# A change to a kernel

A Trainium2 kernel in Tile for eight cores. Each change is traced through the code before it is run; then its result is given, and at the end why.

## The inputs

From the reference program:

~~~python
D_MODEL = 2048
BATCH = 1
SEQ = 512
DEPTH = 1
MEM_LEN = 256
HEAD_DIM = 128
N_CONV_GROUPS = 4
CONV_W = N_CONV_GROUPS * HEAD_DIM
CONV_K = 31
N_FOX_HEADS = 8
FOX_W = N_FOX_HEADS * HEAD_DIM
N_MEM_HEADS = 4
MEM_W = N_MEM_HEADS * HEAD_DIM
MIX_W = CONV_W + FOX_W + MEM_W
Q_BLOCK = 128
EPS = 1e-6
FORGET_BIAS_INIT = 2.0
SPLITS = (
    CONV_W,
    2 * CONV_W,
    3 * CONV_W,
    3 * CONV_W + FOX_W,
    3 * CONV_W + 2 * FOX_W,
    3 * CONV_W + 3 * FOX_W,
    3 * CONV_W + 3 * FOX_W + N_FOX_HEADS,
    3 * CONV_W + 4 * FOX_W + N_FOX_HEADS,
    3 * CONV_W + 4 * FOX_W + N_FOX_HEADS + MEM_W,
)
D_IN = 3 * CONV_W + 4 * FOX_W + N_FOX_HEADS + 2 * MEM_W
kernel_name = "hybrid_conformer_fox_memory_layer"
_drawn_inputs = setup_float32
def setup_float32(seed: int = 0) -> dict:
    key = jax.random.key(0)
    ks = jax.random.split(key, 16)
    n = jax.random.normal
    f32 = jnp.float32
    return {
        "x": n(ks[0], (BATCH, SEQ, D_MODEL), f32),
        "mem": n(ks[1], (BATCH, MEM_LEN, D_MODEL), f32),
        "norm_g": 1.0 + 0.05 * n(ks[2], (DEPTH, D_MODEL), f32),
        "mem_norm_g": 1.0 + 0.05 * n(ks[3], (DEPTH, D_MODEL), f32),
        "w_in": n(ks[4], (DEPTH, D_MODEL, D_IN), f32) * D_MODEL ** -0.5,
        "b_f": FORGET_BIAS_INIT + 0.1 * n(ks[5], (DEPTH, N_FOX_HEADS), f32),
        "conv_w": n(ks[6], (DEPTH, CONV_K, CONV_W), f32) * CONV_K ** -0.5,
        "conv_b": 0.02 * n(ks[7], (DEPTH, CONV_W), f32),
        "conv_ln_g": 1.0 + 0.05 * n(ks[8], (DEPTH, CONV_W), f32),
        "conv_ln_b": 0.02 * n(ks[9], (DEPTH, CONV_W), f32),
        "w_conv_pw": n(ks[10], (DEPTH, CONV_W, CONV_W), f32) * CONV_W ** -0.5,
        "w_mem_kv": n(ks[11], (DEPTH, D_MODEL, 2 * MEM_W), f32) * D_MODEL ** -0.5,
        "w_out": n(ks[12], (DEPTH, MIX_W, D_MODEL), f32) * MIX_W ** -0.5,
        "final_g": 1.0 + 0.05 * n(ks[13], (D_MODEL,), f32),
    }
def setup_float32(seed=0):
    import zlib
    import numpy as np
    out = dict(_drawn_inputs(seed))
    spreads = {}
    factors = {'norm_g': 2.746,
     'mem_norm_g': 8.0,
     'b_f': 52.72,
     'conv_b': 7.977,
     'conv_ln_g': 5.575,
     'conv_ln_b': 36.416}
    for name, (base, spread) in spreads.items():
        noise = np.random.default_rng([zlib.crc32(name.encode()), seed]).standard_normal(out[name].shape)
        drawn = base * np.exp(spread * noise) if base else spread * noise
        out[name] = __import__('jax').numpy.asarray(drawn.astype(out[name].dtype))
    for name, factor in factors.items():
        out[name] = (out[name] * factor).astype(out[name].dtype)
    return out
def setup_inputs():
    return {k: jnp.asarray(v).astype(jnp.bfloat16) for k, v in setup_float32(0).items()}
~~~

## The kernel

This version passes the check below.

~~~python
from concourse import mybir
import concourse.bass as bass
BF = mybir.dt.bfloat16
F32 = mybir.dt.float32
I32 = mybir.dt.int32
ALU = mybir.AluOpType
ACTF = mybir.ActivationFunctionType
AX = mybir.AxisListType
ET = mybir.EngineType
EPS = 1e-6
AXES = ("core_a", "core_b", "hbm")
GROUPS = [list(range(8))]
D = 2048
NEG = -1e30
QSCALE = 128.0 ** -0.5
def input_shard_spec():
    return {
        "x": (None, None, AXES),
        "mem": (None, None, AXES),
        "norm_g": (None, AXES),
        "mem_norm_g": (None, AXES),
        "conv_w": (None, None, AXES),
        "conv_b": (None, AXES),
        "w_mem_kv": (None, None, AXES),
        "w_out": (None, None, AXES),
        "final_g": (AXES,),
    }
def kernel(tc, ins, outs):
    nc = tc.nc
    out = outs[0]
    V, A, P, T, SP = nc.vector, nc.scalar, nc.gpsimd, nc.tensor, nc.sync
    SYNC = mybir.DependencyInfo(mybir.DependencyClass.Sync, mybir.DependencyReason.DATA)
    with (
        tc.sbuf_pool(name="sb", bufs=1) as sb,
        tc.sbuf_pool(name="wk", bufs=2) as wk,
        tc.psum_pool(name="pp", bufs=2) as pp,
        tc.psum_pool(name="pm", bufs=4) as pm,
        tc.psum_pool(name="pz", bufs=1) as pz,
        tc.manual_schedule(engines={ET.PE, ET.DVE, ET.Activation}),
    ):
        def st(shape, dt, name):
            return sb.tile(shape, dt, name=name, tag=name)
        def pmt(shape, dt, name):
            return pm.tile(shape, dt, name=name, tag="pm")
        xT = [st([128, 8, 512], BF, f"xT{i}") for i in range(2)]
        s_all = st([128, 8, 6], F32, "s_all")
        memT = [st([128, 8, 256], BF, f"memT{i}") for i in range(2)]
        u_all = st([128, 4, 64], BF, "u_all")
        cg_all = st([128, 4, 64], BF, "cg_all")
        kv_all = st([128, 8, 256], BF, "kv_all")
        mq_all = st([128, 8, 64], BF, "mq_all")
        yf_all = [st([128, 8, 128], BF, f"yf_all{i}") for i in range(4)]
        yc_all = st([128, 4, 8, 64], BF, "yc_all")
        ym_all = st([128, 4, 8, 64], BF, "ym_all")
        z_all = [st([128, 8, 258], BF, f"z_all{b}") for b in range(4)]
        shared = [*xT, s_all, *memT, u_all, cg_all, kv_all, mq_all, *yf_all, yc_all, ym_all, *z_all]
        xr = st([128, 4, 256], BF, "xr")
        SP.dma_start(out=xr[:], in_=ins["x"][0, :, :].rearrange("(b p) c -> p b c", p=128))
        gg = st([128, 4], BF, "gg")
        A.dma_start(out=gg[:, 0:2], in_=ins["norm_g"][0, :].rearrange("(k p) -> p k", p=128))
        mr = st([128, 2, 256], BF, "mr")
        A.dma_start(out=mr[:], in_=ins["mem"][0, :, :].rearrange("(b p) c -> p b c", p=128))
        pid = SP.partition_id()
        w_in = ins["w_in"]
        late, late2, late3 = [], [], []
        def wslice(dst, col, n):
            return SP.dma_start(out=dst, in_=w_in[0, :, bass.ds(col, n)].rearrange("(j p) c -> p j c", p=128))
        def wt(n, name):
            return st([128, 16, n], BF, name)
        w_ab, w_q, w_k, w_v = wt(128, "w_ab"), wt(128, "w_q"), wt(128, "w_k"), wt(130, "w_v")
        w_cg, w_kv, w_mq, w_fg = wt(64, "w_cg"), wt(128, "w_kv"), wt(128, "w_mq"), wt(128, "w_fg")
        w_o = wt(256, "w_o")
        w_pw = st([128, 4, 512], BF, "w_pw")
        cw = st([16, 128], BF, "cw")
        gf = st([128, 256], BF, "gf")
        bf_t = st([128, 1], BF, "bf_t")
        cb_t = st([64, 1], BF, "cb_t")
        lng = st([128, 8], BF, "lng")
        V.memset(cw[:], 0.0)
        cwf = ins["conv_w"][:].flatten()
        wslice(w_ab[:, :, 0:64], pid * 64, 64)
        wslice(w_ab[:, :, 64:128], pid * 64 + 512, 64)
        late.append(wslice(w_q[:], pid * 128 + 1536, 128))
        late.append(wslice(w_k[:], pid * 128 + 2560, 128))
        late.append(wslice(w_v[:, :, 128:129], pid + 4608, 1))
        late.append(wslice(w_v[:, :, 0:128], pid * 128 + 3584, 128))
        late.append(SP.dma_start(out=bf_t[:], in_=ins["b_f"][0:1, bass.ds(pid, 1)].to_broadcast([128, 1])))
        late2.append(SP.dma_start(out=w_kv[:], in_=ins["w_mem_kv"][0, :, :].rearrange("(j p) c -> p j c", p=128)))
        late2.append(wslice(w_cg[:], pid * 64 + 1024, 64))
        late2.append(wslice(w_mq[:], pid * 128 + 5640, 128))
        late2.append(SP.dma_start(out=w_pw[:], in_=ins["w_conv_pw"][0, :, :].rearrange("(p c) o -> p c o", c=4)))
        late3.append(wslice(w_fg[:], pid * 128 + 4616, 128))
        late3.append(SP.dma_start(out=w_o[:, 0:4, :], in_=ins["w_out"][0, 0:512, :].rearrange("(p r) c -> p r c", r=4)))
        late3.append(SP.dma_start(out=w_o[:, 4:16, :], in_=ins["w_out"][0, 512:2048, :].rearrange("(j p) c -> p j c", p=128)))
        def after(group, ev, why):
            for i in group:
                tc.add_manual_dep(i.ins, ev.ins.name, SYNC, reason=why)
        ident = st([128, 128], BF, "ident")
        P.memset(ident[:], 0.0)
        P.affine_select(out=ident[:], in_=ident[:], pattern=[[-1, 128]], compare_op=ALU.not_equal,
                        fill=1.0, base=0, channel_multiplier=1)
        P.dma_start(out=cw[0:15, :], in_=cwf[0:1920].rearrange("(j c) -> j c", c=128))
        P.dma_start(out=cw[15:16, 0:64], in_=cwf[1920:1984].rearrange("(j c) -> j c", c=64))
        P.dma_start(out=gg[:, 2:4], in_=ins["mem_norm_g"][0, :].rearrange("(k p) -> p k", p=128))
        cmask = st([128, 128], BF, "cmask")
        P.memset(cmask[:], 0.0)
        P.affine_select(out=cmask[:], in_=cmask[:], pattern=[[-1, 128]], compare_op=ALU.is_ge,
                        fill=NEG, base=0, channel_multiplier=1)
        P.dma_start(out=cb_t[:], in_=ins["conv_b"][0, :].rearrange("(c o) -> c o", o=1))
        P.dma_start(out=lng[:, 0:4], in_=ins["conv_ln_g"][0, :].rearrange("(p c) -> p c", c=4))
        P.dma_start(out=lng[:, 4:8], in_=ins["conv_ln_b"][0, :].rearrange("(p c) -> p c", c=4))
        P.dma_start(out=gf[:], in_=ins["final_g"][:].rearrange("(o c) -> o c", o=1).to_broadcast([128, 256]))
        onesf = st([128, 128], F32, "onesf")
        V.memset(onesf[:], 1.0)
        mhalf = st([128, 6], F32, "mhalf")
        V.memset(mhalf[:], -0.5)
        warm = st([128, 1], F32, "warm")
        A.activation(warm[:], onesf[:, 0:1], ACTF.Tanh)
        U2 = st([128, 544], BF, "U2")
        V.memset(U2[:], 0.0)
        ones_m = st([128, 128], BF, "ones_m")
        V.memset(ones_m[:], 1.0)
        ones32 = st([1, 512], F32, "ones32")
        V.memset(ones32[:], 1.0)
        id32 = st([128, 128], F32, "id32")
        V.tensor_copy(id32[:], ident[:])
        e2 = st([128, 64], BF, "e2")
        V.tensor_copy(e2[0:64, :], ident[0:64, 0:64])
        V.tensor_copy(e2[64:128, :], ident[64:128, 64:128])
        gT = st([128, 4], F32, "gT")
        V.tensor_copy(gT[:, 0:2], gg[:, 0:2])
        with tc.collective(replica_groups=GROUPS, shared_outs=[t[:] for t in shared], sems=len(shared)) as cc:
            sems = list(cc.sems)
            def bcast(dst, src, **kw):
                sem = sems.pop(0)
                inc = cc.remote_dma_broadcast_einops(dst, src, remote_sem=sem, **kw)
                cc.wait_inc(sem, inc, acquire=[dst])
            ROWS = dict(rearrange="R (a b) (S f) -> S (R a) b f", sizes={"a": 16, "b": 4, "f": 64})
            ssq = st([128, 6], F32, "ssq")
            sqj = st([128, 256], BF, "sqj")
            for b in range(4):
                A.activation(sqj[:], xr[:, b, :], ACTF.Square, accum_out=ssq[:, b:b + 1])
            xg = [st([128, 4, 128], BF, f"xg{kk}") for kk in range(2)]
            for kk in range(2):
                ps_t = pmt([128, 4, 128], BF, f"ps_t{kk}")
                for b in range(4):
                    T.transpose(ps_t[:, b, :], xr[:, b, kk * 128:(kk + 1) * 128], ident[:])
                V.tensor_scalar(xg[kk][:], ps_t[:], gT[:, kk:kk + 1], None, ALU.mult)
            sqk = st([128, 256], BF, "sqk")
            for b in range(2):
                ev = V.tensor_tensor_reduce(out=sqk[:], in0=mr[:, b, :], in1=mr[:, b, :], scale=1.0, scalar=0.0,
                                            op0=ALU.mult, op1=ALU.add, accum_out=ssq[:, 4 + b:5 + b])
            for kk in range(2):
                bcast(xT[kk][:], xg[kk][:].rearrange("p b f -> p (b f)"), repeat="R p f -> S p R f")
                if kk == 0:
                    bcast(s_all[:].bitcast(I32), ssq[:].bitcast(I32), repeat="R p f -> S p R f")
            after(late, ev, "x goes first")
            ps_mt = pmt([128, 2, 256], BF, "ps_mt")
            for kk in range(2):
                for b in range(2):
                    T.transpose(ps_mt[:, kk, b * 128:(b + 1) * 128], mr[:, b, kk * 128:(kk + 1) * 128], ident[:])
            ps_cw = pmt([128, 16], BF, "ps_cw")
            T.transpose(ps_cw[:], cw[:], ident[0:16, 0:16])
            cwT = st([128, 16], F32, "cwT")
            V.tensor_copy(cwT[:], ps_cw[:])
            taps = st([128, 16, 64], BF, "taps")
            V.tensor_tensor(out=taps[:], in0=e2[:].unsqueeze(1).to_broadcast([128, 16, 64]),
                            in1=cwT[:].unsqueeze(2).to_broadcast([128, 16, 64]), op=ALU.mult)
            V.tensor_copy(gT[:, 2:4], gg[:, 2:4])
            ps_wm = pmt([128, 512], F32, "ps_wm")
            for i in range(9):
                T.matmul(ps_wm[:], lhsT=ones_m[:], rhs=U2[:, 0:512], start=True, stop=True)
            rc = st([128, 6], F32, "rc")
            V.reduce_sum(rc[:], s_all[:].rearrange("p r f -> p f r"), axis=AX.X)
            V.tensor_scalar(rc[:], rc[:], 1.0 / D, EPS, ALU.mult, ALU.add)
            P.tensor_tensor(out=rc[:], in0=rc[:], in1=mhalf[:], op=ALU.pow)
            dg = st([128, 6, 128], F32, "dg")
            for b in range(6):
                V.tensor_scalar(dg[:, b, :], id32[:], rc[:, b:b + 1], None, ALU.mult)
            mg = [st([128, 256], BF, f"mg{kk}") for kk in range(2)]
            for kk in range(2):
                V.tensor_scalar(mg[kk][:], ps_mt[:, kk, :], gT[:, 2 + kk:3 + kk], None, ALU.mult)
                bcast(memT[kk][:], mg[kk][:], repeat="R p f -> S p R f")
            def mm(ps, w, src, lo, hi):
                for i in range(lo, hi):
                    kk, r = i // 8, i % 8
                    T.matmul(ps, lhsT=w[:, 2 * r + kk, :], rhs=src[kk][:, r, :], start=(i == 0), stop=(i == 15))
            def proj(w, name, lo=0, hi=16, ps=None):
                if ps is None:
                    ps = pp.tile([128, 512], F32, name=name, tag="pp")
                mm(ps[:], w, xT, lo, hi)
                return ps
            ps_ab = proj(w_ab, "ps_ab", 0, 8)
            ps_R = pmt([128, 512], F32, "ps_R")
            T.matmul(ps_R[:], lhsT=onesf[:], rhs=dg[:, 0:4, :].rearrange("p b f -> p (b f)"), start=True, stop=True)
            R = st([128, 512], F32, "R")
            A.activation(R[:], ps_R[:], ACTF.Copy)
            ps_Rm = pmt([128, 256], F32, "ps_Rm")
            T.matmul(ps_Rm[:], lhsT=onesf[:], rhs=dg[:, 4:6, :].rearrange("p b f -> p (b f)"), start=True, stop=True)
            Rm = st([128, 256], F32, "Rm")
            A.activation(Rm[:], ps_Rm[:], ACTF.Copy)
            proj(w_ab, "ps_ab", 8, 16, ps_ab)
            ab = wk.tile([128, 512], F32, name="ab", tag="g")
            V.tensor_tensor(out=ab[64:128, :], in0=ps_ab[64:128, :], in1=R[64:128, :], op=ALU.mult)
            th = wk.tile([64, 512], F32, name="th", tag="t")
            A.activation(th[:], ab[64:128, :], ACTF.Tanh, scale=0.5)
            V.tensor_tensor(out=ab[0:64, :], in0=ps_ab[0:64, :], in1=R[0:64, :], op=ALU.mult)
            V.scalar_tensor_tensor(out=U2[0:64, 30:542], in0=th[:], scalar=1.0, in1=ab[0:64, :], op0=ALU.add, op1=ALU.mult)
            V.tensor_copy(U2[64:128, 29:541], U2[0:64, 30:542])
            ps = proj(w_q, "ps_q")
            qT = st([128, 512], BF, "qT")
            V.scalar_tensor_tensor(out=qT[:], in0=ps[:], scalar=QSCALE, in1=R[:], op0=ALU.mult, op1=ALU.mult)
            ps_c = pmt([128, 256], F32, "ps_c")
            for jj in range(16):
                for h in range(2):
                    T.matmul(ps_c[h * 64:(h + 1) * 64, :], lhsT=taps[:, jj, :], rhs=U2[:, 2 * jj + h * 256:2 * jj + h * 256 + 256],
                             start=(jj == 0), stop=(jj == 15))
            cb32 = st([64, 1], F32, "cb32")
            V.tensor_copy(cb32[:], cb_t[:])
            u_c = st([64, 512], BF, "u_c")
            for h in range(2):
                ev = V.tensor_scalar(u_c[:, h * 256:(h + 1) * 256], ps_c[h * 64:(h + 1) * 64, :], 0.5, cb32[:, 0:1], ALU.mult, ALU.add)
            bcast(u_all[:], u_c[:], **ROWS)
            after(late2, ev, "u goes first")
            ps = proj(w_k, "ps_k")
            kT = st([128, 512], BF, "kT")
            V.tensor_tensor(out=kT[:], in0=ps[:], in1=R[:], op=ALU.mult)
            v_sb = st([128, 4, 128], BF, "v_sb")
            fz = st([128, 4], F32, "fz")
            bf32 = st([128, 1], F32, "bf32")
            V.tensor_copy(bf32[:], bf_t[:])
            ln32 = st([128, 8], F32, "ln32")
            V.tensor_copy(ln32[:], lng[:])
            ps_v = [pz.tile([128, 2, 129], F32, name=f"ps_v{hb}", tag=f"pz{hb}") for hb in range(2)]
            def vproj(b):
                for i in range(16):
                    kk, r = i // 8, i % 8
                    T.matmul(ps_v[b // 2][:, b % 2, :], lhsT=xT[kk][:, r, b * 128:(b + 1) * 128],
                             rhs=w_v[:, 2 * r + kk, 0:129], start=(i == 0), stop=(i == 15))
            vproj(0)
            vproj(1)
            ps_m = pmt([128, 128], F32, "ps_m")
            for c in range(4):
                T.matmul(ps_m[:, 0:64], lhsT=ones_m[:], rhs=u_all[:, c, :], start=(c == 0), stop=(c == 3))
            for b in range(2):
                A.activation(v_sb[:, b, :], ps_v[0][:, b, 0:128], ACTF.Copy, scale=rc[:, b:b + 1])
            V.tensor_tensor(out=fz[:, 0:2], in0=ps_v[0][:, :, 128], in1=rc[:, 0:2], op=ALU.mult)
            ud = st([128, 4, 64], F32, "ud")
            mu = st([128, 64], F32, "mu")
            usq = st([128, 4, 64], BF, "usq")
            V.tensor_scalar(mu[:], ps_m[:, 0:64], -1.0 / 512, None, ALU.mult)
            V.tensor_tensor(out=ud[:], in0=u_all[:], in1=mu[:].unsqueeze(1).to_broadcast([128, 4, 64]), op=ALU.add)
            V.tensor_tensor(out=usq[:], in0=ud[:], in1=ud[:], op=ALU.mult)
            vproj(2)
            vproj(3)
            for c in range(4):
                T.matmul(ps_m[:, 64:128], lhsT=ones_m[:], rhs=usq[:, c, :], start=(c == 0), stop=(c == 3))
            V.tensor_tensor(out=fz[:, 2:4], in0=ps_v[1][:, :, 128], in1=rc[:, 2:4], op=ALU.mult)
            V.tensor_scalar(fz[:], fz[:], bf32[:, 0:1], None, ALU.add)
            na = st([128, 4], F32, "na")
            V.scalar_tensor_tensor(out=na[:], in0=fz[:], scalar=-1.0, in1=fz[:], op0=ALU.mult, op1=ALU.min)
            rv = st([128, 64], F32, "rv")
            V.tensor_scalar(rv[:], ps_m[:, 64:128], 1.0 / 512, EPS, ALU.mult, ALU.add)
            ee = st([128, 4], F32, "ee")
            A.activation(ee[:], na[:], ACTF.Exp)
            ln = st([128, 4], F32, "ln")
            A.activation(ln[:], ee[:], ACTF.Ln, bias=1.0)
            A.activation(rv[:], rv[:], ACTF.Ln)
            for b in range(2, 4):
                A.activation(v_sb[:, b, :], ps_v[1][:, b - 2, 0:128], ACTF.Copy, scale=rc[:, b:b + 1])
            A.activation(rv[:], rv[:], ACTF.Exp, scale=-0.5)
            lf = st([128, 4], F32, "lf")
            V.scalar_tensor_tensor(out=lf[:], in0=fz[:], scalar=0.0, in1=ln[:], op0=ALU.min, op1=ALU.subtract)
            ps_kv = pp.tile([128, 256], F32, name="ps_kv", tag="pp")
            mm(ps_kv[:], w_kv, memT, 0, 16)
            ps_f = pmt([1, 512], F32, "ps_f")
            for b in range(4):
                T.transpose(ps_f[:, b * 128:(b + 1) * 128], lf[:, b:b + 1], id32[:])
            kv = st([128, 256], BF, "kv")
            ev = V.tensor_tensor(out=kv[:], in0=ps_kv[:], in1=Rm[:], op=ALU.mult)
            bcast(kv_all[:], kv[:], repeat="R p f -> S p R f")
            after(late3, ev, "keys go first")
            crow = st([1, 512], F32, "crow")
            V.tensor_tensor_scan(out=crow[:], data0=ones32[:], data1=ps_f[:], initial=0.0, op0=ALU.mult, op1=ALU.add)
            ps_cg = pp.tile([128, 256], F32, name="ps_cg", tag="pp")
            for i in range(16):
                kk, r = i // 8, i % 8
                for h in range(2):
                    T.matmul(ps_cg[h * 64:(h + 1) * 64, :], lhsT=w_cg[:, 2 * r + kk, :], rhs=xT[kk][:, r, h * 256:(h + 1) * 256],
                             start=(i == 0), stop=(i == 15))
            ps_b = pmt([128, 512], F32, "ps_b")
            T.matmul(ps_b[:], lhsT=onesf[0:1, :], rhs=crow[:], start=True, stop=True)
            cbc = st([128, 512], F32, "cbc")
            A.activation(cbc[:], ps_b[:], ACTF.Copy)
            cg = st([64, 512], BF, "cg")
            for h in range(2):
                V.tensor_tensor(out=cg[:, h * 256:(h + 1) * 256], in0=ps_cg[h * 64:(h + 1) * 64, :],
                                in1=R[h * 64:(h + 1) * 64, h * 256:(h + 1) * 256], op=ALU.mult)
            bcast(cg_all[:], cg[:], **ROWS)
            V.tensor_tensor(out=ud[:], in0=ud[:], in1=rv[:].unsqueeze(1).to_broadcast([128, 4, 64]), op=ALU.mult)
            V.tensor_tensor(out=ud[:], in0=ud[:], in1=ln32[:, 0:4].unsqueeze(2).to_broadcast([128, 4, 64]), op=ALU.mult)
            V.tensor_tensor(out=ud[:], in0=ud[:], in1=ln32[:, 4:8].unsqueeze(2).to_broadcast([128, 4, 64]), op=ALU.add)
            ut = st([128, 4, 64], F32, "ut")
            A.activation(ut[:], ud[:], ACTF.Tanh, scale=0.5)
            us = st([128, 4, 64], BF, "us")
            PT = st([128, 4, 512], BF, "PT")
            nm = st([128, 4], F32, "nm")
            rl = st([128, 4], F32, "rl")
            pes = [None] * 4
            def scores(qb):
                n = (qb + 1) * 128
                ps_s = pmt([128, 512], F32, f"ps_s{qb}")
                T.matmul(ps_s[:, 0:n], lhsT=qT[:, qb * 128:n], rhs=kT[:, 0:n], start=True, stop=False)
                T.matmul(ps_s[:, qb * 128:n], lhsT=ident[:], rhs=cmask[:], start=False, stop=True)
                s_sb = wk.tile([128, 512], F32, name="s_sb", tag="s_sb", bufs=4)
                V.tensor_tensor_reduce(out=s_sb[:, 0:n], in0=ps_s[:, 0:n], in1=cbc[:, 0:n], scale=1.0, scalar=-3.0e38,
                                       op0=ALU.subtract, op1=ALU.max, accum_out=nm[:, qb:qb + 1])
                V.tensor_scalar(nm[:, qb:qb + 1], nm[:, qb:qb + 1], -1.0, None, ALU.mult)
                pe = wk.tile([128, 512], BF, name="pe", tag="pe", bufs=4)
                A.activation(pe[:, 0:n], s_sb[:, 0:n], ACTF.Exp, bias=nm[:, qb:qb + 1], accum_out=rl[:, qb:qb + 1])
                pes[qb] = pe
            def normp(qb):
                n = (qb + 1) * 128
                V.reciprocal(rl[:, qb:qb + 1], rl[:, qb:qb + 1])
                V.tensor_scalar(pes[qb][:, 0:n], pes[qb][:, 0:n], rl[:, qb:qb + 1], 0.5, ALU.mult, ALU.mult)
            def probsT(qb):
                n = (qb + 1) * 128
                ps_p = pmt([128, 4, 128], BF, f"ps_p{qb}")
                for kb in range(qb + 1):
                    T.transpose(ps_p[:, kb, :], pes[qb][:, kb * 128:(kb + 1) * 128], ident[:])
                V.tensor_copy(PT[:, 0:qb + 1, qb * 128:n], ps_p[:, 0:qb + 1, :])
            def rgate(src, name):
                t = st([128, 4, 64], F32, "t" + name)
                A.activation(t[:], src, ACTF.Tanh, scale=0.5)
                s_ = st([128, 4, 64], F32, "s" + name)
                V.scalar_tensor_tensor(out=s_[:], in0=t[:], scalar=1.0, in1=src, op0=ALU.add, op1=ALU.mult)
                return s_
            ps = proj(w_mq, "ps_mq", 0, 8)
            V.scalar_tensor_tensor(out=us[:], in0=ut[:], scalar=1.0, in1=ud[:], op0=ALU.add, op1=ALU.mult)
            scores(0)
            scores(1)
            proj(w_mq, "ps_mq", 8, 16, ps)
            mq = st([128, 512], BF, "mq")
            V.tensor_tensor(out=mq[:], in0=ps[:], in1=R[:], op=ALU.mult)
            bcast(mq_all[:], mq[:], rearrange="R p (S f) -> S p R f", sizes={"f": 64})
            scores(2)
            scores(3)
            normp(0)
            normp(1)
            mv = st([128, 2, 4, 128], BF, "mv")
            ps_vt = pz.tile([128, 2, 4, 128], BF, name="ps_vt", tag="pz0")
            for mb in range(2):
                for h in range(4):
                    T.transpose(ps_vt[:, mb, h, :], kv_all[:, 4 + h, mb * 128:(mb + 1) * 128], ident[:])
            ps_w = pz.tile([128, 4, 64], F32, name="ps_w", tag="pz1")
            for co in range(4):
                for ci in range(4):
                    T.matmul(ps_w[:, co, :], lhsT=w_pw[:, ci, co::4], rhs=us[:, ci, :], start=(ci == 0), stop=(ci == 3))
            sgc = rgate(cg_all[:], "gc")
            y_c = st([128, 4, 64], BF, "y_c")
            V.scalar_tensor_tensor(out=y_c[:], in0=ps_w[:], scalar=0.25, in1=sgc[:], op0=ALU.mult, op1=ALU.mult)
            bcast(yc_all[:], y_c[:], repeat="R p c f -> S p c R f")
            A.activation(mv[:], ps_vt[:], ACTF.Copy)
            ps = proj(w_fg, "ps_fg", 0, 3)
            probsT(0)
            probsT(1)
            proj(w_fg, "ps_fg", 3, 5, ps)
            nm2 = st([128, 2], F32, "nm2")
            rl2 = st([128, 2], F32, "rl2")
            pe2 = st([128, 2, 256], BF, "pe2")
            PTm = st([128, 2, 2, 128], BF, "PTm")
            ps_ms = pmt([128, 2, 256], F32, "ps_ms")
            for h in range(4):
                t = h % 2
                T.matmul(ps_ms[t * 64:(t + 1) * 64, h // 2, :], lhsT=mq_all[:, h, :], rhs=kv_all[:, h, :], start=True, stop=True)
            V.reduce_max(nm2[:], ps_ms[:], axis=AX.X)
            V.tensor_scalar(nm2[:], nm2[:], -QSCALE, None, ALU.mult)
            for i in range(2):
                A.activation(pe2[:, i, :], ps_ms[:, i, :], ACTF.Exp, scale=QSCALE, bias=nm2[:, i:i + 1], accum_out=rl2[:, i:i + 1])
            normp(2)
            normp(3)
            proj(w_fg, "ps_fg", 5, 10, ps)
            probsT(2)
            probsT(3)
            V.reciprocal(rl2[:], rl2[:])
            for i in range(2):
                V.tensor_scalar(pe2[:, i, :], pe2[:, i, :], rl2[:, i:i + 1], 0.5, ALU.mult, ALU.mult)
            ps_mp = pmt([128, 2, 2, 128], BF, "ps_mp")
            for i in range(2):
                for mb in range(2):
                    T.transpose(ps_mp[:, mb, i, :], pe2[:, i, mb * 128:(mb + 1) * 128], ident[:])
            proj(w_fg, "ps_fg", 10, 16, ps)
            A.activation(PTm[:], ps_mp[:], ACTF.Copy)
            fg = wk.tile([128, 512], F32, name="fg", tag="g")
            ft = wk.tile([128, 512], F32, name="ft", tag="t")
            for h in range(2):
                sl = slice(h * 256, (h + 1) * 256)
                V.tensor_tensor(out=fg[:, sl], in0=ps[:, sl], in1=R[:, sl], op=ALU.mult)
                A.activation(ft[:, sl], fg[:, sl], ACTF.Tanh, scale=0.5)
            ps_o = pmt([128, 512], F32, "ps_o")
            y_f = st([128, 512], BF, "y_f")
            for qb in range(4):
                sl = slice(qb * 128, (qb + 1) * 128)
                for kb in range(qb + 1):
                    T.matmul(ps_o[:, sl], lhsT=v_sb[:, kb, :], rhs=PT[:, kb, sl], start=(kb == 0), stop=(kb == qb))
            ps_z = [pz.tile([128, 256], F32, name=f"ps_z{i}", tag=f"pz{i}") if i < 2 else
                    pp.tile([128, 256], F32, name=f"ps_z{i}", tag="pp") for i in range(4)]
            def zrow(b, src, base, first, last):
                for c in range(4):
                    T.matmul(ps_z[b][:], lhsT=src[:, c, 2 * b:2 * b + 2, :].rearrange("p r f -> p (r f)"),
                             rhs=w_o[:, base + c, :], start=(first and c == 0), stop=(last and c == 3))
            sgm = rgate(mq_all[:, 4:8, :], "gm")
            ps_om = pmt([128, 4, 64], F32, "ps_om")
            for h in range(4):
                for mb in range(2):
                    T.matmul(ps_om[:, h, :], lhsT=mv[:, mb, h, :], rhs=PTm[:, mb, h // 2, (h % 2) * 64:(h % 2) * 64 + 64],
                             start=(mb == 0), stop=(mb == 1))
            y_m = st([128, 4, 64], BF, "y_m")
            V.tensor_tensor(out=y_m[:], in0=ps_om[:], in1=sgm[:], op=ALU.mult)
            bcast(ym_all[:], y_m[:], repeat="R p c f -> S p c R f")
            zrow(0, yc_all, 0, True, False)
            zrow(1, yc_all, 0, True, False)
            zrow(2, yc_all, 0, True, False)
            for qb in range(4):
                sl = slice(qb * 128, (qb + 1) * 128)
                V.scalar_tensor_tensor(out=fg[:, sl], in0=ft[:, sl], scalar=1.0, in1=fg[:, sl], op0=ALU.add, op1=ALU.mult)
                V.tensor_tensor(out=y_f[:, sl], in0=fg[:, sl], in1=ps_o[:, sl], op=ALU.mult)
                bcast(yf_all[qb][:], y_f[:, sl], repeat="R p f -> S p R f")
            zrow(3, yc_all, 0, True, False)
            for b in range(4):
                zrow(b, ym_all, 12, False, False)
            def zfox(b):
                for r in range(8):
                    T.matmul(ps_z[b][:], lhsT=yf_all[b][:, r, :], rhs=w_o[:, 4 + r, :], start=False, stop=(r == 7))
            def zout(b):
                zf = wk.tile([128, 256], F32, name="zf", tag="zf")
                V.tensor_tensor(out=zf[:], in0=ps_z[b][:], in1=xr[:, b, :], op=ALU.add)
                zs = wk.tile([128, 258], BF, name="zs", tag="zs", bufs=4)
                zj = wk.tile([128, 256], BF, name="zj", tag="zj")
                A.activation(zj[:], zf[:], ACTF.Square, accum_out=zs[:, 256:258].bitcast(F32))
                V.tensor_tensor(out=zs[:, 0:256], in0=zf[:], in1=gf[:], op=ALU.mult)
                bcast(z_all[b][:].bitcast(I32), zs[:].bitcast(I32), repeat="R p f -> S p R f")
            for b in range(4):
                zfox(b)
                zout(b)
            for b in range(4):
                s1 = wk.tile([128, 1], F32, name="s1", tag="s1")
                V.reduce_sum(s1[:], z_all[b][:, :, 256:258].bitcast(F32).rearrange("p r o -> p (r o)"), axis=AX.X)
                V.tensor_scalar(s1[:], s1[:], 1.0 / D, EPS, ALU.mult, ALU.add)
                P.tensor_tensor(out=s1[:], in0=s1[:], in1=mhalf[:, 0:1], op=ALU.pow)
                ob = wk.tile([128, 8, 256], BF, name="ob", tag="ob", bufs=4)
                V.tensor_scalar(ob[:], z_all[b][:, :, 0:256], s1[:, 0:1], None, ALU.mult)
                SP.dma_start(out=out[0, b * 128:(b + 1) * 128, :], in_=ob[:].rearrange("p r c -> p (r c)"))
~~~

## The check

Each version is built for the chip and then run in the instruction-level simulator with its race detector on. The run must end, and the outputs must be finite and agree with the reference within bounds. A version can fail by a data race, a semaphore race, a deadlock, NaN or inf, wrong values, a read of memory that it has not written, or a refusal by the build. The simulator fills memory that was never written with NaN and refuses most reads of bytes that still belong to an earlier tile. Tile gives a tile its slot at its first write; tiles of one tag take their slots in the order in which the code first writes them, while other ready work may be reordered; a deadlock over slots is found when the kernel is built.

## Change 1, to the kernel above

~~~diff
--- before.py
+++ after.py
@@ -1,5 +1,6 @@
 from concourse import mybir
 import concourse.bass as bass
+from concourse.libnrt import PhysicalAddress, get_dma_mask_from_physical, logical_to_physical_core_id
 BF = mybir.dt.bfloat16
 F32 = mybir.dt.float32
 I32 = mybir.dt.int32
@@ -389,8 +390,19 @@
             for i in range(2):
                 for mb in range(2):
                     T.transpose(ps_mp[:, mb, i, :], pe2[:, i, mb * 128:(mb + 1) * 128], ident[:])
-            proj(w_fg, "ps_fg", 10, 16, ps)
+            sgm = rgate(mq_all[:, 4:8, :], "gm")
+            proj(w_fg, "ps_fg", 10, 13, ps)
             A.activation(PTm[:], ps_mp[:], ACTF.Copy)
+            ps_om = pmt([128, 4, 64], F32, "ps_om")
+            for h in range(4):
+                for mb in range(2):
+                    T.matmul(ps_om[:, h, :], lhsT=mv[:, mb, h, :], rhs=PTm[:, mb, h // 2, (h % 2) * 64:(h % 2) * 64 + 64],
+                             start=(mb == 0), stop=(mb == 1))
+            y_m = st([128, 4, 64], BF, "y_m")
+            V.tensor_tensor(out=y_m[:], in0=ps_om[:], in1=sgm[:], op=ALU.mult)
+            bcast(ym_all[:], y_m[:], repeat="R p c f -> S p c R f")
+            proj(w_fg, "ps_fg", 13, 16, ps)
+            A.activation(warm[:], onesf[:, 0:1], ACTF.Tanh)
             fg = wk.tile([128, 512], F32, name="fg", tag="g")
             ft = wk.tile([128, 512], F32, name="ft", tag="t")
             for h in range(2):
@@ -409,26 +421,18 @@
                 for c in range(4):
                     T.matmul(ps_z[b][:], lhsT=src[:, c, 2 * b:2 * b + 2, :].rearrange("p r f -> p (r f)"),
                              rhs=w_o[:, base + c, :], start=(first and c == 0), stop=(last and c == 3))
-            sgm = rgate(mq_all[:, 4:8, :], "gm")
-            ps_om = pmt([128, 4, 64], F32, "ps_om")
-            for h in range(4):
-                for mb in range(2):
-                    T.matmul(ps_om[:, h, :], lhsT=mv[:, mb, h, :], rhs=PTm[:, mb, h // 2, (h % 2) * 64:(h % 2) * 64 + 64],
-                             start=(mb == 0), stop=(mb == 1))
-            y_m = st([128, 4, 64], BF, "y_m")
-            V.tensor_tensor(out=y_m[:], in0=ps_om[:], in1=sgm[:], op=ALU.mult)
-            bcast(ym_all[:], y_m[:], repeat="R p c f -> S p c R f")
             zrow(0, yc_all, 0, True, False)
             zrow(1, yc_all, 0, True, False)
             zrow(2, yc_all, 0, True, False)
+            for h in range(2):
+                sl = slice(h * 256, (h + 1) * 256)
+                V.tensor_tensor(out=fg[:, sl], in0=fg[:, sl], in1=ps_o[:, sl], op=ALU.mult)
             for qb in range(4):
                 sl = slice(qb * 128, (qb + 1) * 128)
-                V.scalar_tensor_tensor(out=fg[:, sl], in0=ft[:, sl], scalar=1.0, in1=fg[:, sl], op0=ALU.add, op1=ALU.mult)
-                V.tensor_tensor(out=y_f[:, sl], in0=fg[:, sl], in1=ps_o[:, sl], op=ALU.mult)
+                V.scalar_tensor_tensor(out=y_f[:, sl], in0=ft[:, sl], scalar=1.0, in1=fg[:, sl], op0=ALU.add, op1=ALU.mult)
                 bcast(yf_all[qb][:], y_f[:, sl], repeat="R p f -> S p R f")
+            A.activation(warm[:], onesf[:, 0:1], ACTF.Sqrt)
             zrow(3, yc_all, 0, True, False)
-            for b in range(4):
-                zrow(b, ym_all, 12, False, False)
             def zfox(b):
                 for r in range(8):
                     T.matmul(ps_z[b][:], lhsT=yf_all[b][:, r, :], rhs=w_o[:, 4 + r, :], start=False, stop=(r == 7))
@@ -439,15 +443,32 @@
                 zj = wk.tile([128, 256], BF, name="zj", tag="zj")
                 A.activation(zj[:], zf[:], ACTF.Square, accum_out=zs[:, 256:258].bitcast(F32))
                 V.tensor_tensor(out=zs[:, 0:256], in0=zf[:], in1=gf[:], op=ALU.mult)
-                bcast(z_all[b][:].bitcast(I32), zs[:].bitcast(I32), repeat="R p f -> S p R f")
+                return zs
+            zs = []
             for b in range(4):
+                zrow(b, ym_all, 12, False, False)
                 zfox(b)
-                zout(b)
+                zs.append(zout(b))
+            zsem = [sems.pop(0) for _ in range(4)]
+            for arm in tc.SwitchCoreId([ET.Pool], n=256):
+                rank = arm.logical % 8
+                base = arm.logical - rank
+                phys = [logical_to_physical_core_id(base + r, arm.node_id_4 & 1, trn_type="TRN2") for r in range(8)]
+                masks = [get_dma_mask_from_physical(p, phys[0]) for p in phys]
+                to = PhysicalAddress.from_phys(phys[0])
+                for b in range(4):
+                    cc.remote_dma(z_all[b][:, rank, :].bitcast(I32), zs[b][:].bitcast(I32), remote_sem=zsem[b], pid=to.pnc,
+                                  routing_id=to.rid, dma_engine_mask=masks[rank])
+                if rank == 0:
+                    for b in range(4):
+                        cc.wait_inc(zsem[b], sum(m.bit_count() for m in masks), acquire=[z_all[b][:]])
+            epst = st([128, 1], F32, "epst")
+            V.memset(epst[:], EPS)
             for b in range(4):
                 s1 = wk.tile([128, 1], F32, name="s1", tag="s1")
                 V.reduce_sum(s1[:], z_all[b][:, :, 256:258].bitcast(F32).rearrange("p r o -> p (r o)"), axis=AX.X)
-                V.tensor_scalar(s1[:], s1[:], 1.0 / D, EPS, ALU.mult, ALU.add)
-                P.tensor_tensor(out=s1[:], in0=s1[:], in1=mhalf[:, 0:1], op=ALU.pow)
+                A.activation(s1[:], s1[:], ACTF.Sqrt, scale=1.0 / D, bias=epst[:])
+                V.reciprocal(s1[:], s1[:])
                 ob = wk.tile([128, 8, 256], BF, name="ob", tag="ob", bufs=4)
                 V.tensor_scalar(ob[:], z_all[b][:, :, 0:256], s1[:, 0:1], None, ALU.mult)
                 SP.dma_start(out=out[0, b * 128:(b + 1) * 128, :], in_=ob[:].rearrange("p r c -> p (r c)"))
~~~

### Trace

1. Hunks in order.
- Import: three names from `concourse.libnrt`.
- Mixing tail: `sgm`, `ps_om` (tag `pm`), `y_m` and the `ym_all` broadcast move before the last `w_fg` products. `proj` 10..16 splits into 10..13 and 13..16. A Tanh on `warm` is added.
- Fox gate: `fg` is multiplied by `ps_o` in halves, then `(ft+1)*fg` gives `y_f`. A Sqrt on `warm` is added. The `zrow(b, ym_all, ...)` calls move into the final loop.
- `zout` returns `zs` and no longer broadcasts. Four semaphores are popped, and a Pool switch over core ids issues `cc.remote_dma` to `phys[0]`, with waits under `if rank == 0`.
- The last loop uses Sqrt with bias `epst` plus `V.reciprocal` in place of Pool `pow`.

2. Does the new `pm` order block? The first writes from the mixer on run ps_p0, ps_p1, ps_ms, ps_p2, ps_p3, ps_mp, ps_om, ps_o. With 4 slots, ps_om takes the slot of ps_ms, whose readers are `V.reduce_max` and the two Exp activations. Those stand before `normp(2)`. ps_o takes the slot of ps_p2, read by the copy in `probsT(2)`. Both sets of readers precede the new writer in code, so no wait points backwards.

3. Can PE, ACT and DVE wait in a circle? The PE order is the ps_mp transposes, `w_fg` 10..12, the ps_om products, then `w_fg` 13..15. The ps_om products need `PTm`, an ACT copy queued after the Tanh of `rgate`. That Tanh needs only `mq_all`, which was broadcast before `scores(2)`. The copy needs ps_mp, which is earlier on PE. DVE runs the `sgm` operation, then `y_m`, which waits for ps_om. `mv` is written by ACT earlier. No circle forms.

4. Do the split `w_fg` products keep their sum? `start=(i == 0)` was at i=0 in the first part and `stop` is at i=15. Between them PE writes ps_om with its own start flags. The Trainium skill's PSUM page says a starting matmul clears the bits of its own 2 KiB bank only. ps_om is in a `pm` bank and ps_fg in a `pp` bank, so the partial sum survives. The variable `ps` is not rebound in between.

5. Is the gate algebra equal? Before, the value was `((ft+1)*fg)*ps_o`; now it is `(ft+1)*(fg*ps_o)`. Slices 0:256 and 256:512 cover the four 128-column blocks, and the intermediate stays fp32 in `fg`. `ft` is made from the earlier `fg`, and the in-place write follows that read in code. One PSUM operand per instruction remains. The values agree.

6. Does moving `zrow(b, ym_all, 12, False, False)` alter the sums? For b=0 the order is yc with start, ym, then fox with `stop=(r == 7)`. For b=3 it is the same. Each ps_z has its own bank: pz0, pz1 and two `pp` slots. The `pp` order is ps_mq, ps_fg, ps_z2, ps_z3, and the readers of ps_mq (`mq`) and ps_fg (`fg`) precede. This closes.

7. Are the semaphores enough? `shared` holds 2 xT, s_all, 2 memT, u, cg, kv, mq, 4 yf, yc, ym and 4 z: 19. The broadcasts left number 15 and four are popped at `zsem`, making 19. `zs` has `bufs=4`, so four tiles stay alive until the sends. The list `zs` does not collide with the local name in `zout`.

8. What does the wait on rank 0 count? Eight senders each use `masks[rank]`, and the target is `sum(m.bit_count() for m in masks)`. All eight send to slice `z_all[b][:, rank, :]`, including rank 0 itself, so all eight slices are filled there. What one `remote_dma` adds per mask bit is not shown by the printed lines; nothing contradicts the sum.

9. Is the Sqrt legal? `epst` is [128,1] F32, set by `V.memset` before use, and the scale is 1/D. ACT computes func(scale*in+bias), so Sqrt(sum/D+EPS) and `V.reciprocal` give the old power -0.5. The ACT loss of accuracy is small against bf16 output.

10. Who writes `z_all` on ranks 1 to 7? Take rank 3. The send is `cc.remote_dma(z_all[b][:, rank, :]..., pid=to.pnc, ...)` with `to = PhysicalAddress.from_phys(phys[0])`. For r=3 the bytes land in rank 0's slice 3. No line sends to rank 3, and the old `bcast(z_all[b][:]...)` is gone. So rank 3's four z_all tiles are never written, and its arm has no wait. The same holds for rank 7.

11. Does rank 3 still read them? The last loop stands outside the switch: `V.reduce_sum(s1[:], z_all[b][:, :, 256:258]...)` runs on every core. For b=0 it reads 128x8 words that are NaN-filled memory. The Sqrt, the reciprocal, `ob` and the store `out[0, b * 128:(b + 1) * 128, :]` then carry NaN. Nothing orders or guards this by rank. No peer writes those bytes either, so it is not a race.

12. Could only rank 0's output count? Rank 0's result is complete by steps 8 and 9. The `if rank == 0` looks intended for a reader of the first core's copy alone. Whether the check reads that copy alone is not printed. As stated, outputs must be finite and NaN on the way is a fault.

13. Weighing. Steps 2 to 9 close. The certain finding on every schedule is steps 10 and 11: seven of the eight cores normalise unwritten z_all. The forecast is NaN met at the first `reduce_sum` on a core other than rank 0 and carried to its `out`. An uninitialised-read report is the same event under another name. The chance of a pass rests on only rank 0's output being judged.

Verdict before the run: it produces NaN or inf (chance of passing: 42 in 100).

### Result

The version read memory that it had not written, or went out of bounds.

~~~text
concourse.bass_interp.WorkerFailure: Worker process crashed during simulation: 4 (exit code 1), 5 (exit code 1), 6 (exit code 1), 7 (exit code 1), 8 (exit code 1)
Worker 4 raised RuntimeError: Attempt to read data for sbuf tensor z_all0_126 (id: 21) accessed memory that's uninitialized
(The other workers' errors are in this exception's `raised`, and on stderr.)
~~~

## Trying a fix

Steps 10 and 11 found this: `z_all0_126` is `z_all[0]`, which worker 4, the one quoted, reads before any write. All sends go to `phys[0]`, though every core stores `out`. The repair restores the all-core broadcast for all four tiles.

~~~diff
--- before.py
+++ after.py
@@ -450,17 +450,5 @@
                 zfox(b)
                 zs.append(zout(b))
-            zsem = [sems.pop(0) for _ in range(4)]
-            for arm in tc.SwitchCoreId([ET.Pool], n=256):
-                rank = arm.logical % 8
-                base = arm.logical - rank
-                phys = [logical_to_physical_core_id(base + r, arm.node_id_4 & 1, trn_type="TRN2") for r in range(8)]
-                masks = [get_dma_mask_from_physical(p, phys[0]) for p in phys]
-                to = PhysicalAddress.from_phys(phys[0])
-                for b in range(4):
-                    cc.remote_dma(z_all[b][:, rank, :].bitcast(I32), zs[b][:].bitcast(I32), remote_sem=zsem[b], pid=to.pnc,
-                                  routing_id=to.rid, dma_engine_mask=masks[rank])
-                if rank == 0:
-                    for b in range(4):
-                        cc.wait_inc(zsem[b], sum(m.bit_count() for m in masks), acquire=[z_all[b][:]])
+                bcast(z_all[b][:].bitcast(I32), zs[b][:].bitcast(I32), repeat="R p f -> S p R f")
             epst = st([128, 1], F32, "epst")
             V.memset(epst[:], EPS)
~~~

Each of the four broadcasts fills all eight slices of one `z_all` tile on every core, and its `wait_inc` makes the later reads wait. They take the last four of the 19 semaphores, and `zs` has four slots. The earlier `ym_all` send, the reordered gate and the Sqrt ending stay. The remaining risk is a fault in the Sqrt ending that the stop at `z_all` hid, such as an accuracy miss; the arithmetic agrees, so a pass is likely. Chance of passing: 91 in 100.

The patched version passed the check.

The pass bears out the missing data on the cores other than rank 0, and the patch cures it: every core receives all eight slices again. It gives up the change's gather to rank 0, and the three imported names are now unused. The moved memory mixer, the reordered gate and the Sqrt ending passed together; none was run alone. The run does not tell which cores' outputs are compared. The patched version was not run on a chip.

## Why change 1 failed

The deciding rule comes from the check: a version can fail by a read of memory that it has not written. A declared count brings no data: by default `cc.wait_inc` executes nothing, and the join pads the other arms up to rank 0's count. Before the change, `bcast(z_all[b][:]...)` filled every core.

On a chip (not run), ranks 1 to 7 would normalise stale bytes into `out`, while rank 0 gets all eight slices.

The trace in hindsight. The forecast had the place and cause right but named the wrong event: NaN, where the simulator refused the read itself. Steps 10 and 11 decided it. Step 11's "then carry NaN" is false: the run stopped at the read of `z_all0`. Step 13's "carried to its `out`" is false likewise. Its sentence that an uninitialised-read report "is the same event under another name" is false too: the check lists the two faults apart, and the refusal ends the run before any value is computed from those bytes. So is its sentence that the chance of a pass rests on only rank 0's output being judged: the read is refused on the other ranks whichever output is compared. The doubt in step 12, whether only rank 0 is judged, stays open, since the patched version fills every core. Step 8 rested on an unprinted rule about mask bits; the patched version drops that count. Step 13 says seven cores; the message lists five workers and does not map them to ranks.

To carry over. When a broadcast is replaced by sends to one core, check every later read of the destination that still runs on all cores: a receiver that gets nothing must have those bytes written by someone or skip the read.
